# A change to a kernel

A Trainium2 kernel in Tile for eight cores. Each change is traced through the code before it is run; then its result is given, and at the end why.

## The reference

~~~python
import jax, jax.numpy as jnp
from jax import lax
import numpy as np
D_MODEL = 2048
BATCH = 1
SEQ = 256
DEPTH = 1
N_ATTN_HEADS = 8
ATTN_HEAD_DIM = 128
ATTN_WIDTH = N_ATTN_HEADS * ATTN_HEAD_DIM
Q_BLOCK = 128
LRU_WIDTH = D_MODEL // 2
LRU_BLOCKS = 8
LRU_BLOCK = LRU_WIDTH // LRU_BLOCKS
CONV_WIDTH = 4
LRU_C = 8.0
D_FF = ((8 * D_MODEL // 3 + 255) // 256) * 256
N_MOD = 9
EPS = 1e-6
IN_WIDTHS = (ATTN_WIDTH, ATTN_WIDTH, ATTN_WIDTH, LRU_WIDTH, LRU_WIDTH, D_MODEL, D_MODEL)
IN_TOTAL = sum(IN_WIDTHS)
IN_SPLITS = tuple(int(s) for s in np.cumsum(IN_WIDTHS)[:-1])
kernel_name = "hybrid_stickbreak_rglru_macaron_adaln"
def rms_norm(x, g):
    xf = x.astype(jnp.float32)
    y = xf * lax.rsqrt(jnp.mean(xf * xf, axis=-1, keepdims=True) + EPS)
    return (y * g.astype(jnp.float32)).astype(x.dtype)
def modulate(x, shift, scale):
    return x * (1.0 + scale[:, None, :]) + shift[:, None, :]
def swiglu(x, w_in, w_out):
    gate, up = jnp.split(x @ w_in, 2, axis=-1)
    return (jax.nn.silu(gate) * up) @ w_out
def causal_depthwise_conv(x, w, b):
    y = lax.conv_general_dilated(
        x, w[:, None, :].astype(x.dtype), window_strides=(1,),
        padding=[(CONV_WIDTH - 1, 0)],
        dimension_numbers=("NWC", "WIO", "NWC"),
        feature_group_count=x.shape[-1])
    return y + b
def stick_breaking_attention(q, k, v):
    S = q.shape[2]
    scale = ATTN_HEAD_DIM ** -0.5
    outs = []
    for blk in range(S // Q_BLOCK):
        q0 = blk * Q_BLOCK
        n_keys = q0 + Q_BLOCK
        qb = q[:, :, q0:n_keys]
        kb = k[:, :, :n_keys]
        vb = v[:, :, :n_keys]
        z = jnp.einsum("bhqd,bhkd->bhqk", qb, kb).astype(jnp.float32) * scale
        t_idx = q0 + jnp.arange(Q_BLOCK)[:, None]
        s_idx = jnp.arange(n_keys)[None, :]
        before = s_idx < t_idx
        log_keep = jnp.where(before, jax.nn.log_sigmoid(-z), 0.0)
        rev = lax.cumsum(log_keep, axis=3, reverse=True)
        between = jnp.concatenate([rev[..., 1:], jnp.zeros_like(rev[..., :1])], axis=-1)
        w = jnp.where(before, jnp.exp(jax.nn.log_sigmoid(z) + between), 0.0)
        outs.append(jnp.einsum("bhqk,bhkd->bhqd", w.astype(vb.dtype), vb))
    return jnp.concatenate(outs, axis=2)
def rg_lru(x, w_r, b_r, w_i, b_i, lam):
    B, S, C = x.shape
    xb = x.reshape(B, S, LRU_BLOCKS, LRU_BLOCK)
    r = jax.nn.sigmoid(jnp.einsum("bsnc,ncd->bsnd", xb, w_r).reshape(B, S, C) + b_r)
    i = jax.nn.sigmoid(jnp.einsum("bsnc,ncd->bsnd", xb, w_i).reshape(B, S, C) + b_i)
    log_a = -LRU_C * r.astype(jnp.float32) * jax.nn.softplus(-lam.astype(jnp.float32))
    a = jnp.exp(log_a)
    u = jnp.sqrt(-jnp.expm1(2.0 * log_a)) * (i * x).astype(jnp.float32)
    def combine(left, right):
        a_l, b_l = left
        a_r, b_r2 = right
        return a_l * a_r, a_r * b_l + b_r2
    _, h = lax.associative_scan(combine, (a, u), axis=1)
    return h.astype(x.dtype)
def hybrid_mixer(h, w_in, conv_w, conv_b, w_r, b_r, w_i, b_i, lam, w_br_attn, w_br_lru, w_out):
    B, S, _ = h.shape
    q, k, v, xr, gr, g_attn, g_lru = jnp.split(h @ w_in, IN_SPLITS, axis=-1)
    def heads(t):
        return t.reshape(B, S, N_ATTN_HEADS, ATTN_HEAD_DIM).transpose(0, 2, 1, 3)
    y_attn = stick_breaking_attention(heads(q), heads(k), heads(v))
    y_attn = y_attn.transpose(0, 2, 1, 3).reshape(B, S, ATTN_WIDTH)
    xr = causal_depthwise_conv(xr, conv_w, conv_b)
    y_lru = rg_lru(xr, w_r, b_r, w_i, b_i, lam) * jax.nn.gelu(gr)
    merged = (jax.nn.sigmoid(g_attn) * (y_attn @ w_br_attn)
              + jax.nn.sigmoid(g_lru) * (y_lru @ w_br_lru))
    return merged @ w_out
def setup_float32(seed: int = 0) -> dict:
    key = jax.random.key(0)
    ks = jax.random.split(key, 24)
    f32 = jnp.float32
    def nrm(k, shape, std):
        return jax.random.normal(k, shape, f32) * std
    u = jax.random.uniform(ks[13], (DEPTH, LRU_WIDTH), f32, 0.9, 0.999)
    a0 = u ** (1.0 / LRU_C)
    lam = jnp.log(a0) - jnp.log1p(-a0)
    return {
        "x": nrm(ks[0], (BATCH, SEQ, D_MODEL), 1.0),
        "c": nrm(ks[1], (BATCH, D_MODEL), 1.0),
        "w_ada": nrm(ks[2], (DEPTH, D_MODEL, N_MOD * D_MODEL), 0.5 * D_MODEL ** -0.5),
        "b_ada": nrm(ks[3], (DEPTH, N_MOD * D_MODEL), 0.01),
        "norm_ffn1": 1.0 + nrm(ks[4], (DEPTH, D_MODEL), 0.01),
        "w_ffn1_in": nrm(ks[5], (DEPTH, D_MODEL, 2 * D_FF), D_MODEL ** -0.5),
        "w_ffn1_out": nrm(ks[6], (DEPTH, D_FF, D_MODEL), D_FF ** -0.5),
        "norm_mix": 1.0 + nrm(ks[7], (DEPTH, D_MODEL), 0.01),
        "w_in": nrm(ks[8], (DEPTH, D_MODEL, IN_TOTAL), D_MODEL ** -0.5),
        "conv_w": nrm(ks[9], (DEPTH, CONV_WIDTH, LRU_WIDTH), CONV_WIDTH ** -0.5),
        "conv_b": nrm(ks[10], (DEPTH, LRU_WIDTH), 0.01),
        "w_rg_gate": nrm(ks[11], (DEPTH, LRU_BLOCKS, LRU_BLOCK, LRU_BLOCK), LRU_BLOCK ** -0.5),
        "b_rg_gate": nrm(ks[12], (DEPTH, LRU_WIDTH), 0.01),
        "w_in_gate": nrm(ks[14], (DEPTH, LRU_BLOCKS, LRU_BLOCK, LRU_BLOCK), LRU_BLOCK ** -0.5),
        "b_in_gate": nrm(ks[15], (DEPTH, LRU_WIDTH), 0.01),
        "lru_lambda": lam,
        "w_branch_attn": nrm(ks[16], (DEPTH, ATTN_WIDTH, D_MODEL), ATTN_WIDTH ** -0.5),
        "w_branch_lru": nrm(ks[17], (DEPTH, LRU_WIDTH, D_MODEL), LRU_WIDTH ** -0.5),
        "w_out": nrm(ks[18], (DEPTH, D_MODEL, D_MODEL), D_MODEL ** -0.5),
        "norm_ffn2": 1.0 + nrm(ks[19], (DEPTH, D_MODEL), 0.01),
        "w_ffn2_in": nrm(ks[20], (DEPTH, D_MODEL, 2 * D_FF), D_MODEL ** -0.5),
        "w_ffn2_out": nrm(ks[21], (DEPTH, D_FF, D_MODEL), D_FF ** -0.5),
        "norm_final": 1.0 + nrm(ks[22], (D_MODEL,), 0.01),
    }
def reference_float32(x, c, w_ada, b_ada, norm_ffn1, w_ffn1_in, w_ffn1_out, norm_mix, w_in,
              conv_w, conv_b, w_rg_gate, b_rg_gate, w_in_gate, b_in_gate, lru_lambda,
              w_branch_attn, w_branch_lru, w_out, norm_ffn2, w_ffn2_in, w_ffn2_out,
              norm_final):
    h = x
    c_act = jax.nn.silu(c)
    for l in range(DEPTH):
        mod = c_act @ w_ada[l] + b_ada[l]
        sh1, sc1, g1, sh2, sc2, g2, sh3, sc3, g3 = jnp.split(mod, N_MOD, axis=-1)
        y = modulate(rms_norm(h, norm_ffn1[l]), sh1, sc1)
        h = h + 0.5 * g1[:, None, :] * swiglu(y, w_ffn1_in[l], w_ffn1_out[l])
        y = modulate(rms_norm(h, norm_mix[l]), sh2, sc2)
        h = h + g2[:, None, :] * hybrid_mixer(
            y, w_in[l], conv_w[l], conv_b[l], w_rg_gate[l], b_rg_gate[l],
            w_in_gate[l], b_in_gate[l], lru_lambda[l],
            w_branch_attn[l], w_branch_lru[l], w_out[l])
        y = modulate(rms_norm(h, norm_ffn2[l]), sh3, sc3)
        h = h + 0.5 * g3[:, None, :] * swiglu(y, w_ffn2_in[l], w_ffn2_out[l])
    return rms_norm(h, norm_final)
_drawn_inputs = setup_float32
def setup_float32(seed=0):
    import zlib
    import numpy as np
    out = dict(_drawn_inputs(seed))
    spreads = {}
    factors = {'b_ada': 5.525,
     'norm_ffn1': 8.0,
     'norm_mix': 8.0,
     'conv_b': 8.0,
     'w_rg_gate': 2.8,
     'b_rg_gate': 64.0,
     'b_in_gate': 59.212,
     'norm_ffn2': 56.606,
     'norm_final': 31.828}
    for name, (base, spread) in spreads.items():
        noise = np.random.default_rng([zlib.crc32(name.encode()), seed]).standard_normal(out[name].shape)
        drawn = base * np.exp(spread * noise) if base else spread * noise
        out[name] = __import__('jax').numpy.asarray(drawn.astype(out[name].dtype))
    for name, factor in factors.items():
        out[name] = (out[name] * factor).astype(out[name].dtype)
    return out
def setup_inputs():
    return {k: jnp.asarray(v).astype(jnp.bfloat16) for k, v in setup_float32(0).items()}
def reference(**inputs):
    out = reference_float32(**{k: v.astype(jnp.float32) for k, v in inputs.items()})
    return jax.tree.map(lambda v: v.astype(jnp.bfloat16), out)
~~~

## The kernel

This version passes the check below. Parts that the changes do not touch are left out, as marked.

~~~python
from concourse import mybir
import concourse.bass as bass
from concourse.masks import make_lower_triangular, make_upper_triangular
F32 = mybir.dt.float32
BF = mybir.dt.bfloat16
U16 = mybir.dt.uint16
ALU = mybir.AluOpType
ACT = mybir.ActivationFunctionType
ET = mybir.EngineType
D = 2048
NT = 256
DFF = 5632
FC = 704
# ... lines 14 to 20 stand in the diff
    nc = tc.nc
    V, S, T, G, SP = nc.vector, nc.scalar, nc.tensor, nc.gpsimd, nc.sync
    pid = SP.partition_id()
# ... lines 24 to 53 stand in the diff
        wp = es.enter_context(tc.tile_pool(name="wp", bufs=1))
        acc = es.enter_context(tc.tile_pool(name="acc", bufs=6, space=bass.MemoryType.PSUM))
        mis = es.enter_context(tc.tile_pool(name="mis", bufs=2, space=bass.MemoryType.PSUM))
        es.enter_context(tc.manual_schedule(engines={ET.PE, ET.SP, ET.Pool, ET.Activation, ET.DVE}))
        def sb(name, shape, dt=F32, tag=None, bufs=1):
            if tag is None:
                return pool.tile(shape, dt, name=name)
            return pool.tile(shape, dt, name=name, tag=tag, bufs=bufs)
        def w8(name, shape):
            return wp.tile(shape, BF, name=name, tag="w8", bufs=4)
        def wslot(name, shape, tag, dt=BF):
            return wp.tile(shape, dt, name=name, tag=tag, bufs={"finA": 4, "finB": 4, "fout": 6, "wa": 6}[tag])
        def pacc(name, shape=(128, 512), dt=F32):
            return acc.tile(list(shape), dt, name=name, tag="acc", bufs=6)
        def pmis(name, shape=(128, 512), dt=F32):
            return mis.tile(list(shape), dt, name=name, tag="mis", bufs=2)
        shg = [sb(f"shg{i}", [128, 8, 2], BF) for i in range(3)]
        ey = [sb(f"ey{t}", [128, 8, 272], BF) for t in range(2)]
        rv = [sb(f"rv{t}", [128, 8, 256], BF) for t in range(2)]
        ya, yl = rv
        em = [sb(f"em{t}", [128, 8, 256], BF) for t in range(2)]
        hx = [sb(f"hx{t}", [128, 8, 256], BF) for t in range(2)]
        hg = rv + em + hx
# ... lines 77 to 83 left out
        def xchg(dst, src, repeat=None, rearrange=None):
            s = cc.sems[next(semi)]
            if repeat:
                inc = cc.remote_dma_broadcast_einops(dst, src, remote_sem=s, repeat=repeat)
            else:
                inc = cc.remote_dma_broadcast_einops(dst, src, remote_sem=s, rearrange=rearrange)
            cc.wait_inc(s, inc, acquire=[dst])
        AG = "R p f -> S p R f"
        A2A = "R p S f -> S p R f"
        vcc = sb("vcc", [16, 128], BF)
        SP.dma_start(out=vcc[:], in_=ins["c"][0].rearrange("(k d) -> k d", d=128))
        vb = sb("vb", [20, 128], BF)
        S.dma_start(out=vb[0:18, :], in_=ins["b_ada"][0].rearrange("(m d) -> m d", d=D)[:, bass.ds(pida * 256, 256)].rearrange("m (t d) -> m t d", t=2))
        S.dma_start(out=vb[18:20, :], in_=ins["norm_ffn1"][0][bass.ds(pida * 256, 256)].rearrange("(t d) -> t d", t=2))
        vr = sb("vr", [14, 128], BF)
        def sload(out, in_):
            small.append(lambda: SP.dma_start(out=out, in_=in_))
        for i, n in enumerate(["norm_mix", "norm_ffn2"]):
            sload(vr[2 * i:2 * i + 2, :], ins[n][0][bass.ds(pid * 256, 256)].rearrange("(t d) -> t d", t=2))
        sload(vr[4:6, :], ins["norm_final"][bass.ds(pid * 256, 256)].rearrange("(t d) -> t d", t=2))
        sload(vr[6:10, :], ins["conv_w"][0][:, bass.ds(pid * 128, 128)])
# ... lines 105 to 154 stand in the diff
        G.affine_select(out=identf[:], in_=identf[:], compare_op=ALU.is_equal, fill=0.0, base=0, pattern=[[-1, 128]], channel_multiplier=1)
        ltri = sb("ltri", [128, 128])
        make_lower_triangular(nc, ltri[:], -1.0, diag=True)
        negm = sb("negm", [128, 128], BF)
        make_lower_triangular(nc, negm[:], -1e30, diag=True)
        mhalf = sb("mhalf", [128, 2])
        V.memset(mhalf[:], -0.5)
        nonesf = sb("nonesf", [128, 128])
# ... lines 163 to 173 left out
        T.transpose(pv[:, 0:16], vcc[:], ident[0:16, 0:16])
        vT = sb("vT", [128, 64])
        cf = sb("cf", [128, 16])
        S.activation(cf[:], pv[:, 0:16], ACT.Silu)
        cact = sb("cact", [128, 16, 2], BF)
        V.tensor_copy(cact[:, :, 0], cf[:])
        V.tensor_sub(cact[:, :, 1], cf[:], cact[:, :, 0])
        def bada(m):
            return vT[:, 16 + 2 * m:18 + 2 * m]
        mods = sb("mods", [128, 18])
        def ada(m):
# ... lines 185 to 191 stand in the diff
        dg = sb("dg", [128, 2, 128])
        rstd = sb("rstd", [128, 256])
        def expand(cols, out, name):
            for u in range(2):
                V.tensor_scalar(out=dg[:, u, :], in0=identf[:], scalar1=cols[:, u:u + 1], scalar2=None, op0=ALU.mult)
            ps = pmis(name, (128, 256))
# ... lines 198 to 228 stand in the diff
        T.transpose(pv[:, 16:36], vb[:], ident[0:20, 0:20])
        V.tensor_copy(vT[:, 16:36], pv[:, 16:36])
        pxo = pmis("pxo", [128, 2, 256], BF)
        for t in range(2):
            for u in range(2):
                T.transpose(pxo[:, t, u * 128:(u + 1) * 128], xo[:, u, t * 128:(t + 1) * 128], ident[:])
        xTo = sb("xTo", [128, 2, 256], BF)
        S.copy(xTo[:], pxo[:])
        ada(1)
        a1 = sb("a1", [128, 2])
        V.scalar_tensor_tensor(out=a1[:], in0=mods[:, 2:4], scalar=1.0, in1=vT[:, 34:36], op0=ALU.add, op1=ALU.mult)
        pst = pacc("pstx", (128, 2))
        for t in range(2):
# ... lines 242 to 255 stand in the diff
            for p in range(0, n, 2):
                seq += [(i, a) for i in range(16 - tail, 16) for a in range(p, min(n, p + 2))]
            for i, a in seq:
                if mid and i == 13:
                    mid()
# ... lines 261 to 267 stand in the diff
            S.copy(b2[:, 2 * j + 1:2 * j + 2], psu[:, 256:257])
            ug = pool.tile([128, 256], F32, name=f"f2g{j}", tag="unsc", bufs=4)
            V.tensor_mul(ug[:], psg[:, 0:256], rstd[:])
            s = sil[j % 3]
            S.activation(s[:], ug[:], ACT.Silu, bias=b2[:, 2 * j:2 * j + 1])
# ... lines 273 to 286 stand in the diff
                    sent(j)
# ... lines 288 to 300 stand in the diff
            S.activation(sil[2][64:128, :], um[0:64, :], ACT.Silu, bias=b2[0:64, 10:11])
# ... lines 302 to 339 stand in the diff
        S.activation(spl[:, 0:1], vT[:, 63:64], ACT.Softplus, scale=-1.0)
        V.tensor_scalar(out=spl[:, 1:2], in0=spl[:, 0:1], scalar1=-4.0, scalar2=None, op0=ALU.mult)
        V.tensor_scalar(out=spl[:, 2:3], in0=spl[:, 0:1], scalar1=4.0, scalar2=None, op0=ALU.mult)
# ... lines 343 to 391 stand in the diff
            S.mul(bq[:, n:n + 1], pq[n][:, 256:257], sc)
            u = pool.tile([128, 256], F32, name=f"un{n}", tag="unsc", bufs=4)
            V.tensor_mul(u[:], pq[n][:, 0:256], rstd[:])
            return u
        def qkv_evac(n):
            sc = SCALE if n == 0 else 1.0
            u = unscale(n, sc)
            o = sb(f"qkv{n}", [128, 256], BF)
            S.activation(o[:], u[:], ACT.Identity, bias=bq[:, n:n + 1], scale=sc)
            return o
        tg = [sb(f"tg{n}", [128, 256], tag="tsig", bufs=4) for n in range(4)]
        def gate_evac(n):
            u = unscale(5 + n, 0.5)
# ... lines 405 to 413 stand in the diff
        u = unscale(3)
        S.activation(xrp[:, 3:259], u[:], ACT.Identity, bias=bq[:, 3:4])
        pz = pacc("pz", (128, 384))
        T.matmul(pz[:, 0:256], lhsT=kT[:, 0:128], rhs=qT[:], start=True, stop=False, skip_group_check=True)
        T.matmul(pz[:, 256:384], lhsT=kT[:, 128:256], rhs=qT[:, 128:256], start=False, stop=False, skip_group_check=True)
        T.matmul(pz[:, 0:128], lhsT=ident[:], rhs=negm[:], start=False, stop=False, skip_group_check=True)
        T.matmul(pz[:, 256:384], lhsT=ident[:], rhs=negm[:], start=False, stop=False, skip_group_check=True)
        spz = sb("spz", [128, 3, 128])
        S.activation(spz[:].rearrange("p a b -> p (a b)"), pz[:], ACT.Softplus)
        S.activation(warm[:], mhalf[:], ACT.Exp)
        xc = sb("xc", [128, 256])
        V.tensor_scalar(out=xc[:], in0=xrp[:, 0:256], scalar1=vT[:, 56:57], scalar2=vT[:, 60:61], op0=ALU.mult, op1=ALU.add)
        for j in range(1, 3):
            V.scalar_tensor_tensor(out=xc[:], in0=xrp[:, j:j + 256], scalar=vT[:, 56 + j:57 + j], in1=xc[:], op0=ALU.mult, op1=ALU.add)
        xcb = sb("xcb", [128, 256], BF)
        V.scalar_tensor_tensor(out=xcb[:], in0=xrp[:, 3:259], scalar=vT[:, 59:60], in1=xc[:], op0=ALU.mult, op1=ALU.add)
        mix_mm(4, (0, 1))
        ug = unscale(4)
        gx = sb("gx", [128, 256], tag="tlru", bufs=6)
        V.tensor_scalar(out=gx[:], in0=ug[:], scalar1=bq[:, 4:5], scalar2=None, op0=ALU.add)
        g2t = sb("g2t", [128, 256], tag="tlru", bufs=6)
        G.tensor_mul(g2t[:], gx[:], gx[:])
# ... lines 436 to 446 stand in the diff
        aa = sb("aa", [128, 256], tag="tlru", bufs=6)
# ... lines 448 to 453 stand in the diff
        wz = sb("wz", [128, 384], BF)
        S.activation(wz[:], pz[:], ACT.Exp)
        S.activation(g2t[:], g2t[:], ACT.Tanh, scale=0.7978845608028654)
        pvt = pmis("pvt", [128, 2, 128], BF)
        for b in range(2):
            T.transpose(pvt[:, b, :], vTt[:, b * 128:(b + 1) * 128], ident[:])
        vtok = sb("vtok", [128, 2, 128], BF)
        V.tensor_copy(vtok[:], pvt[:])
        V.scalar_tensor_tensor(out=xc[:], in0=gts[1][:], scalar=1.0, in1=xc[:], op0=ALU.add, op1=ALU.mult)
        t1 = sb("t1", [128, 256], tag="tlru", bufs=6)
        V.tensor_mul(t1[:], aa[:], aa[:])
        V.scalar_tensor_tensor(out=t1[:], in0=t1[:], scalar=1.0, in1=th[:], op0=ALU.add, op1=ALU.mult)
        S.activation(t1[:], t1[:], ACT.Sqrt)
        mix_mm(5, (0, 1))
        pya = pmis("pya", (128, 256))
        T.matmul(pya[:], lhsT=vtok[:, 0, :], rhs=wz[:, 0:256], start=True, stop=False, skip_group_check=True)
        T.matmul(pya[:, 128:256], lhsT=vtok[:, 1, :], rhs=wz[:, 256:384], start=False, stop=True, skip_group_check=True)
        yao = sb("yao", [128, 256], BF)
        V.tensor_copy(yao[:], pya[:])
        xchg(ya[:], yao[:], repeat=AG)
        S.activation(warm[:], mhalf[:], ACT.Silu)
        V.tensor_mul(xc[:], xc[:], t1[:])
        hl = sb("hl", [128, 256], tag="tlru", bufs=6)
# ... lines 477 to 484 stand in the diff
            gate_evac(n)
        mg = [sb(f"mg{t}", [128, 256], BF) for t in range(2)]
# ... lines 487 to 493 stand in the diff
        ada(5)
        g2h = sb("g2h", [128, 2])
# ... lines 496 to 534 stand in the diff
                ph = pmis("ph", (128, 2, 256))
                for u in range(2):
# ... lines 537 to 549 stand in the diff
                if u == 0 and k == 2:
# ... lines 551 to 578 stand in the diff
~~~

## The check

Each version is built for the chip and then run in the instruction-level simulator with its race detector on. The run must end, and the outputs must be finite and agree with the reference within bounds. A version can fail by a data race, a semaphore race, a deadlock, NaN or inf, wrong values, a read of memory that it has not written, or a refusal by the build. The simulator fills memory that was never written with NaN and refuses most reads of bytes that still belong to an earlier tile. Tile gives a tile its slot at its first write; tiles of one tag take their slots in the order in which the code first writes them, while other ready work may be reordered; a deadlock over slots is found when the kernel is built.

## Change 1, to the kernel above

~~~diff
--- before.py
+++ after.py
@@ -14,7 +14,7 @@
 EPS = 1e-6
 GROUP = [list(range(8))]
 SCALE = 128 ** -0.5
-LIMIT = 1000000
+WINDOW = 2.7
 def input_shard_spec():
     return {}
 def kernel(tc, ins, outs):
@@ -24,30 +24,57 @@
     pida = S.partition_id()
     wdmas = []
     small = []
-    def wload(out, in_):
-        n = 2
-        for e in in_.shape:
-            n *= e
-        if n > 300000:
-            h = in_.shape[1] // 2
-            ix = (slice(None),) * (len(in_.shape) - 2)
-            wload(out[(slice(None), slice(0, h)) + ix], in_[(slice(None), slice(0, h)) + ix])
-            wload(out[(slice(None), slice(h, 2 * h)) + ix], in_[(slice(None), slice(h, 2 * h)) + ix])
-            return
+    tiles = {}
+    stream = []
+    state = {"hold": None}
+    def issue(out, in_, cost):
         d = SP.dma_start(out=out, in_=in_)
+        def after(dep, why):
+            tc.add_manual_dep(d.ins, dep.ins.name, mybir.DependencyInfo(mybir.DependencyClass.Sync, mybir.DependencyReason.DATA), reason=why)
         tot = 0
-        for dep, nb in reversed(wdmas):
-            tot += nb
-            if tot >= LIMIT:
-                tc.add_manual_dep(
-                    d.ins, dep.ins.name,
-                    mybir.DependencyInfo(mybir.DependencyClass.Sync, mybir.DependencyReason.DATA),
-                    reason="load window",
-                )
+        for dep, c in reversed(wdmas):
+            tot += c
+            if tot >= WINDOW:
+                after(dep, "load window")
                 break
-        wdmas.append((d, n))
-        if small and len(wdmas) % 2 == 0 and len(wdmas) > 12:
+        if state["hold"] is not None:
+            after(state["hold"], "exchange first")
+            state["hold"] = None
+        wdmas.append((d, cost))
+        if small and len(wdmas) > 11:
             small.pop(0)()
+    def wload(key, alloc, parts):
+        def pieces(out, in_):
+            n = 2
+            for e in in_.shape:
+                n *= e
+            if n > 300000:
+                h = in_.shape[1] // 2
+                ix = (slice(None),) * (len(in_.shape) - 2)
+                return pieces(out[(slice(None), slice(0, h)) + ix], in_[(slice(None), slice(0, h)) + ix]) + pieces(
+                    out[(slice(None), slice(h, 2 * h)) + ix], in_[(slice(None), slice(h, 2 * h)) + ix])
+            return [(out, in_, n / 330e3 * (2 if in_.shape[-1] < 256 else 1))]
+        def start():
+            tiles[key] = alloc()
+            ps = [p for o, i in parts(tiles[key]) for p in pieces(o, i)]
+            stream[0:1] = [(key, lambda p=p: issue(*p), p[2]) for p in ps]
+        stream.append((key, None, start))
+    def step():
+        if stream[0][1] is None:
+            stream[0][2]()
+        key, fn, c = stream.pop(0)
+        fn()
+        return c
+    def feed(us):
+        t = 0.0
+        while stream and t < us:
+            t += step()
+    def hold(ins):
+        state["hold"] = ins
+    def get(key):
+        while any(e[0] == key for e in stream):
+            step()
+        return tiles[key]
     from contextlib import ExitStack
     with ExitStack() as es:
         pool = es.enter_context(tc.tile_pool(name="sb", bufs=1))
@@ -105,50 +132,62 @@
         for i, n in enumerate(["conv_b", "b_rg_gate", "b_in_gate", "lru_lambda"]):
             sload(vr[10 + i:11 + i, :], ins[n][:, bass.ds(pid * 128, 128)])
         wada = ins["w_ada"][0].rearrange("(k p) c -> p k c", p=128)
-        adat = {}
         def load_ada(m):
-            ts = []
             for hf in range(2):
-                t = wslot(f"ada{m}{hf}", [128, 8, 256], "wa")
-                wload(t[:], wada[:, hf * 8:hf * 8 + 8, bass.ds(pid * 256 + m * D, 256)])
-                ts.append(t)
-            adat[m] = ts
+                wload(("ada", m, hf), lambda: wslot(f"ada{m}{hf}", [128, 8, 256], "wa"),
+                      lambda t, hf=hf: [(t[:], wada[:, hf * 8:hf * 8 + 8, bass.ds(pid * 256 + m * D, 256)])])
+        def load_in(which):
+            wi = ins[f"w_{which}_in"][0].rearrange("(k p) c -> p k c", p=128)
+            for i in range(4):
+                ks = slice(4 * i, 4 * i + 4)
+                wload((which, "a", i), lambda i=i: wslot(f"{which}a{i}", [128, 4, 768], "finA"),
+                      lambda t, ks=ks: [(t[:, h:h + 2, g * 384:(g + 1) * 384], wi[:, ks.start + h:ks.start + h + 2, bass.ds(pid * FC + g * DFF, 384)]) for h in (0, 2) for g in range(2)])
+            for i in range(4):
+                ks = slice(4 * i, 4 * i + 4)
+                wload((which, "b", i), lambda i=i: wslot(f"{which}b{i}", [128, 4, 640], "finB"),
+                      lambda t, ks=ks: [
+                          (t[:, :, 0:320], wi[:, ks, bass.ds(pid * FC + 384, 320)]),
+                          (t[:, :, 384:640], wi[:, ks, bass.ds(pid * FC + DFF + 384, 256)]),
+                          (t[:, :, 320:384], wi[:, ks, bass.ds(pid * FC + DFF + 640, 64)])])
+        def in_lhs(which, k, g, j):
+            t = get((which, "a" if j < 3 else "b", k // 4))
+            c0 = g * 384 + j * 128 if j < 3 else {(0, 3): 0, (0, 4): 128, (2, 5): 256, (1, 3): 384, (1, 4): 512}[(g, j)]
+            return t[:, k % 4, c0:c0 + 128]
         xsrc = ins["x"][0].rearrange("(u p) d -> p u d", p=128)
-        xo = sb("xo", [128, 2, 256], BF)
-        wload(xo[:], xsrc[:, :, bass.ds(pid * 256, 256)])
+        win = ins["w_in"][0].rearrange("(k p) c -> p k c", p=128)
+        wload("xo", lambda: sb("xo", [128, 2, 256], BF), lambda t: [(t[:], xsrc[:, :, bass.ds(pid * 256, 256)])])
         load_ada(1)
         load_ada(0)
-        def load_in(which):
-            wi = ins[f"w_{which}_in"][0].rearrange("(k p) c -> p k c", p=128)
-            fa, fb = [], []
-            for i in range(4):
-                t = wslot(f"{which}a{i}", [128, 4, 768], "finA")
-                for g in range(2):
-                    wload(t[:, :, g * 384:(g + 1) * 384], wi[:, 4 * i:4 * i + 4, bass.ds(pid * FC + g * DFF, 384)])
-                fa.append(t)
-            for i in range(4):
-                t = wslot(f"{which}b{i}", [128, 4, 640], "finB")
-                ks = slice(4 * i, 4 * i + 4)
-                wload(t[:, :, 0:320], wi[:, ks, bass.ds(pid * FC + 384, 320)])
-                wload(t[:, :, 384:640], wi[:, ks, bass.ds(pid * FC + DFF + 384, 256)])
-                wload(t[:, :, 320:384], wi[:, ks, bass.ds(pid * FC + DFF + 640, 64)])
-                fb.append(t)
-            return fa, fb
-        def load_out(which):
-            wo = ins[f"w_{which}_out"][0]
-            fo = []
-            for i in range(6):
-                t = wslot(f"{which}o{i}", [128, D], "fout")
-                if i < 5:
-                    wload(t[:], wo[bass.ds(pid * FC + i * 128, 128), :])
-                else:
-                    wload(t[64:128, :], wo[bass.ds(pid * FC + 640, 64), :])
-                fo.append(t)
-            return fo
-        def in_lhs(fa, fb, k, g, j):
-            t = (fa if j < 3 else fb)[k // 4]
-            c0 = g * 384 + j * 128 if j < 3 else {(0, 3): 0, (0, 4): 128, (2, 5): 256, (1, 3): 384, (1, 4): 512}[(g, j)]
-            return t[:, k % 4, c0:c0 + 128]
+        load_in("ffn1")
+        wo1 = ins["w_ffn1_out"][0]
+        for i in range(6):
+            wload(("ffn1", "o", i), lambda i=i: wslot(f"ffn1o{i}", [128, D], "fout"),
+                  lambda t, i=i: [(t[:], wo1[bass.ds(pid * FC + i * 128, 128), :])] if i < 5 else [(t[64:128, :], wo1[bass.ds(pid * FC + 640, 64), :])])
+        for m in (2, 4, 3):
+            load_ada(m)
+        for n in (0, 1, 3, "r", "i", 2, 4):
+            if n in ("r", "i"):
+                g = ins["w_rg_gate" if n == "r" else "w_in_gate"]
+                wload(("wgt", n), lambda n=n: sb(f"wgt{n}", [128, 128], BF), lambda t, g=g: [(t[:], g[0, bass.ds(pid, 1), :, :].rearrange("o c d -> c (o d)"))])
+            else:
+                wload(("wq", n), lambda n=n: wslot(f"wq{n}", [128, 16, 128], "finA" if n in (0, 1, 3) else "finB"),
+                      lambda t, n=n: [(t[:], win[:, :, bass.ds(pid * 128 + n * 1024, 128)])])
+        for i in range(2):
+            wload(("wg", i), lambda i=i: w8(f"wg{i}", [128, 16, 256]), lambda t, i=i: [(t[:], win[:, :, bass.ds(pid * 256 + 5120 + i * D, 256)])])
+        wload("wb", lambda: w8("wb", [128, 2, 8, 256]),
+              lambda t: [(t[:, i, :, :], ins[n][0].rearrange("(k p) c -> p k c", p=128)[:, :, bass.ds(pid * 256, 256)]) for i, n in enumerate(["w_branch_attn", "w_branch_lru"])])
+        wload("wo", lambda: w8("wo", [128, 16, 256]), lambda t: [(t[:], ins["w_out"][0].rearrange("(k p) c -> p k c", p=128)[:, :, bass.ds(pid * 256, 256)])])
+        for m in (5, 7, 6):
+            load_ada(m)
+        load_in("ffn2")
+        load_ada(8)
+        wo2 = ins["w_ffn2_out"][0].rearrange("(r h) d -> h r d", r=8)
+        for j in range(6):
+            p0 = 64 if j == 5 else 0
+            wload(("ffn2", "o", j), lambda j=j: wslot(f"ffn2o{j}", [128, 8, 256], "fout"),
+                  lambda t, j=j, p0=p0: [(t[p0:128, :, :], wo2[j * 128:j * 128 + 128 - p0, :, bass.ds(pid * 256, 256)])])
+        xo = get("xo")
+        feed(6.9)
         ident = sb("ident", [128, 128], BF)
         identf = sb("identf", [128, 128])
         G.memset(identf[:], 1.0)
@@ -185,7 +224,7 @@
             ps = pmis(f"pada{m}", [128, 2, 2])
             for t in range(2):
                 for k in range(16):
-                    T.matmul(ps[:, t, :], lhsT=adat[m][k // 8][:, k % 8, t * 128:(t + 1) * 128], rhs=cact[:, k, :], start=(k == 0), stop=(k == 15))
+                    T.matmul(ps[:, t, :], lhsT=get(("ada", m, k // 8))[:, k % 8, t * 128:(t + 1) * 128], rhs=cact[:, k, :], start=(k == 0), stop=(k == 15))
             V.tensor_add(mods[:, 2 * m:2 * m + 2], ps[:, :, 0], bada(m))
             V.tensor_add(mods[:, 2 * m:2 * m + 2], ps[:, :, 1], mods[:, 2 * m:2 * m + 2])
         sv = sb("sv", [128, 2])
@@ -198,31 +237,46 @@
             T.matmul(ps[:], lhsT=onesf[:], rhs=dg[:].rearrange("p a b -> p (a b)"), start=True, stop=True)
             S.copy(out, ps[:])
         def expand_rstd(name):
-            V.tensor_scalar(out=sv[:], in0=sv[:], scalar1=1.0 / D, scalar2=EPS, op0=ALU.mult, op1=ALU.add)
             G.tensor_tensor(out=sv[:], in0=sv[:], in1=mhalf[:], op=ALU.pow)
             expand(sv, rstd[:], name)
         zs = [sb(f"zs{t}", [128, 256], BF) for t in range(2)]
         sq = [sb(f"sq{t}", [128, 256], BF) for t in range(2)]
-        def finish_h(h, t, ps, gate, base, a, pst):
+        def finish_h(h, t, ps, gate, base, pm, pst):
+            ga, ba = pm
+            z = V.scalar_tensor_tensor(out=zs[t][:], in0=ps, scalar=ga[:, t:t + 1], in1=ba[:, t, :], op0=ALU.mult, op1=ALU.add)
+            xchg(ey[t][:, :, 0:256], zs[t][:], repeat=AG)
             V.scalar_tensor_tensor(out=h[:, t, :], in0=ps, scalar=gate[:, t:t + 1], in1=base[:, t, :], op0=ALU.mult, op1=ALU.add)
-            send_z(h[:, t, :], t, a, pst)
+            stat(h[:, t, :], t, pst)
+            return z
+        def premul(gate, base, a):
+            ga = sb(f"ga{len(pre)}", [128, 2])
+            V.tensor_mul(ga[:], gate[:], a[:])
+            ba = sb(f"ba{len(pre)}", [128, 2, 256], tag="ba", bufs=1)
+            for t in range(2):
+                V.tensor_scalar(out=ba[:, t, :], in0=base[:, t, :], scalar1=a[:, t:t + 1], scalar2=None, op0=ALU.mult)
+            pre.append((ga, ba))
+            return ga, ba
+        pre = []
         def send_z(h, t, a, pst):
             V.tensor_scalar(out=zs[t][:], in0=h, scalar1=a[:, t:t + 1], scalar2=None, op0=ALU.mult)
             xchg(ey[t][:, :, 0:256], zs[t][:], repeat=AG)
+            stat(h, t, pst)
+        def stat(h, t, pst):
             S.activation(sq[t][:], h, ACT.Square)
             for u in range(2):
                 T.matmul(pst[:, u:u + 1], lhsT=sq[t][:, u * 128:(u + 1) * 128], rhs=onesb[:, 0:1], start=(t == 0 and u == 0), stop=(t == 1), skip_group_check=True)
         def send_stat(pst, i):
             s = sb(f"sts{i}", [128, 2])
-            V.tensor_copy(s[:], pst[:])
+            V.tensor_scalar(out=s[:], in0=pst[:], scalar1=1.0 / D, scalar2=EPS / 8, op0=ALU.mult, op1=ALU.add)
             xchg(stg[i][:], s[:], repeat=AG)
         def make_rstd(i):
             V.tensor_reduce(out=sv[:], in_=stg[i][:].rearrange("p r u -> p u r"), axis=mybir.AxisListType.X, op=ALU.add)
             expand_rstd(f"prs{i}")
         def send_shift(i, m):
             s = sb(f"shs{i}", [128, 2], BF)
-            V.tensor_copy(s[:], mods[:, 2 * m:2 * m + 2])
+            d = V.tensor_copy(s[:], mods[:, 2 * m:2 * m + 2])
             xchg(shg[i][:], s[:], repeat=AG)
+            return d
         def put_shift(i):
             for t in range(2):
                 V.tensor_copy(ey[t][:, :, 256:257], shg[i][:, :, t:t + 1])
@@ -242,14 +296,14 @@
             send_z(xTo[:, t, :], t, a1, pst)
         send_stat(pst, 0)
         ada(0)
-        send_shift(0, 0)
+        hold(send_shift(0, 0))
         put_shift(0)
         G1 = [(0, 0), (1, 0), (0, 1), (1, 1), (0, 2), (1, 2)]
         G2 = [(0, 3), (1, 3), (0, 4), (1, 4), (2, 5)]
         b2 = sb("b2", [128, 16])
         hid = [sb(f"hid{j}", [128, 256], BF) for j in range(6)]
         sil = [sb(f"sil{j}", [128, 256]) for j in range(3)]
-        def in_group(fa, fb, tiles, order, mid=None, tail=0):
+        def in_group(which, tiles, order, mid=None, tail=0):
             pss = [pacc(f"p2{g}{j}", (128, 257)) for g, j in tiles]
             n = len(tiles)
             seq = [(i, a) for i in range(16 - tail) for a in range(n)]
@@ -261,7 +315,7 @@
                     mid = None
                 t, r = order[i]
                 g, j = tiles[a]
-                T.matmul(pss[a][:], lhsT=in_lhs(fa, fb, 2 * r + t, g, j), rhs=ey[t][:, r, 0:257], start=(i == 0), stop=(i == 15), skip_group_check=True)
+                T.matmul(pss[a][:], lhsT=in_lhs(which, 2 * r + t, g, j), rhs=ey[t][:, r, 0:257], start=(i == 0), stop=(i == 15), skip_group_check=True)
             return pss
         def evac2(psg, psu, j):
             S.copy(b2[:, 2 * j:2 * j + 1], psg[:, 256:257])
@@ -273,14 +327,17 @@
             uu = pool.tile([128, 256], F32, name=f"f2u{j}", tag="unsc", bufs=4)
             V.tensor_mul(uu[:], psu[:, 0:256], rstd[:])
             V.scalar_tensor_tensor(out=hid[j][:], in0=uu[:], scalar=b2[:, 2 * j + 1:2 * j + 2], in1=s[:], op0=ALU.add, op1=ALU.mult)
+        gfb = sb("gfb", [128, 256])
         def small_cols():
+            assert not small
             pv2 = pmis("pv2", [128, 14], BF)
             T.transpose(pv2[:], vr[:], ident[0:14, 0:14])
             V.tensor_copy(vT[:, 50:64], pv2[:])
+            expand(vT[:, 54:56], gfb[:], "pgf")
         TR = [(t, r) for t in range(2) for r in range(8)]
         RT = [(t, r) for r in range(8) for t in range(2)]
-        def ffn_in(fa, fb, mid, order=TR, between=None, sent=None, after=None):
-            pss = in_group(fa, fb, [(0, 0), (1, 0), (0, 1), (1, 1), (0, 2), (1, 2)], order, mid, tail=4)
+        def ffn_in(which, mid, order=TR, between=None, sent=None, after=None):
+            pss = in_group(which, [(0, 0), (1, 0), (0, 1), (1, 1), (0, 2), (1, 2)], order, mid, tail=4)
             for j in range(3):
                 evac2(pss[2 * j], pss[2 * j + 1], j)
                 if sent:
@@ -288,13 +345,13 @@
             if between:
                 between()
             for j in (3, 4):
-                pss = in_group(fa, fb, [(0, j), (1, j)], order)
+                pss = in_group(which, [(0, j), (1, j)], order)
                 evac2(pss[0], pss[1], j)
                 if sent:
                     sent(j)
                 if after:
                     after(j)
-            (pm,) = in_group(fa, fb, [(2, 5)], order)
+            (pm,) = in_group(which, [(2, 5)], order)
             S.copy(b2[:, 10:11], pm[:, 256:257])
             um = pool.tile([128, 256], F32, name="f2m", tag="unsc", bufs=4)
             V.tensor_mul(um[:], pm[:, 0:256], rstd[:])
@@ -302,38 +359,7 @@
             V.scalar_tensor_tensor(out=hid[5][64:128, :], in0=um[64:128, :], scalar=b2[64:128, 10:11], in1=sil[2][64:128, :], op0=ALU.add, op1=ALU.mult)
             if sent:
                 sent(5)
-        fa1, fb1 = load_in("ffn1")
-        fout1 = load_out("ffn1")
-        load_ada(2)
-        load_ada(4)
-        load_ada(3)
-        win = ins["w_in"][0].rearrange("(k p) c -> p k c", p=128)
-        wq = []
-        for n in range(5):
-            t = wslot(f"wq{n}", [128, 16, 128], "finA" if n < 3 else "finB")
-            wload(t[:], win[:, :, bass.ds(pid * 128 + n * 1024, 128)])
-            wq.append(t)
-        wgt = []
-        for i, n in enumerate(["w_rg_gate", "w_in_gate"]):
-            t = sb(f"wgt{i}", [128, 128], BF)
-            wload(t[:], ins[n][0, bass.ds(pid, 1), :, :].rearrange("o c d -> c (o d)"))
-            wgt.append(t)
-        wg = []
-        for i in range(2):
-            t = w8(f"wg{i}", [128, 16, 256])
-            for hf in range(2):
-                wload(t[:, hf * 8:hf * 8 + 8, :], win[:, hf * 8:hf * 8 + 8, bass.ds(pid * 256 + 5120 + i * D, 256)])
-            wg.append(t)
-        wb = w8("wb", [128, 2, 8, 256])
-        for i, n in enumerate(["w_branch_attn", "w_branch_lru"]):
-            wload(wb[:, i, :, :], ins[n][0].rearrange("(k p) c -> p k c", p=128)[:, :, bass.ds(pid * 256, 256)])
-        wo = w8("wo", [128, 16, 256])
-        for hf in range(2):
-            wload(wo[:, hf * 8:hf * 8 + 8, :], ins["w_out"][0].rearrange("(k p) c -> p k c", p=128)[:, hf * 8:hf * 8 + 8, bass.ds(pid * 256, 256)])
-        load_ada(5)
-        load_ada(7)
-        load_ada(6)
-        ffn_in(fa1, fb1, lambda: make_rstd(0), order=RT, between=small_cols)
+        ffn_in("ffn1", lambda: make_rstd(0), order=RT, between=small_cols)
         hb = sb("hb", [128, 2])
         spl = sb("spl", [128, 3])
         V.tensor_scalar(out=hb[:], in0=vT[:, 61:63], scalar1=0.5, scalar2=None, op0=ALU.mult)
@@ -343,49 +369,60 @@
         part = em
         def out_dims(t):
             pss = {}
-            seq = [(q, j2, k) for k in range(6) for q in range(4) for j2 in range(2)] if t == 0 else [(q, j2, k) for q in range(4) for j2 in range(2) for k in range(6)]
+            seq = [(q, j2, k) for k in range(4) for q in range(4) for j2 in range(2)] + [(q, j2, k) for q in range(4) for k in (4, 5) for j2 in range(2)] if t == 0 else [(q, j2, k) for q in range(4) for j2 in range(2) for k in range(6)]
             for q, j2, k in seq:
                 if q not in pss:
                     pss[q] = pacc(f"po{t}{q}")
                 c0 = (2 * (2 * q + j2) + t) * 128
                 p0 = 64 if k == 5 else 0
-                T.matmul(pss[q][:, j2 * 256:(j2 + 1) * 256], lhsT=fout1[k][p0:128, c0:c0 + 128], rhs=hid[k][p0:128, :], start=(k == 0 and j2 == 0), stop=(k == 5), skip_group_check=True)
+                T.matmul(pss[q][:, j2 * 256:(j2 + 1) * 256], lhsT=get(("ffn1", "o", k))[p0:128, c0:c0 + 128], rhs=hid[k][p0:128, :], start=(k == 0 and j2 == 0), stop=(k == 5), skip_group_check=True)
             for q in range(4):
                 if q % 2 == 0:
                     S.copy(part[t][:, 2 * q:2 * q + 2, :], pss[q][:])
                 else:
-                    V.tensor_copy(part[t][:, 2 * q:2 * q + 2, :], pss[q][:])
+                    d = V.tensor_copy(part[t][:, 2 * q:2 * q + 2, :], pss[q][:])
             xchg(rv[t][:], part[t][:], rearrange=A2A)
+            return d
         def rs_sum(t, name):
             ps = pmis(name, (128, 256))
             for r in range(8):
                 T.matmul(ps[:], lhsT=ident[:], rhs=rv[t][:, r, :], start=(r == 0), stop=(r == 7))
             return ps
-        out_dims(0)
+        d0 = out_dims(0)
         ada(2)
-        out_dims(1)
         ada(4)
+        hold(d0)
+        feed(0.1)
         g1h = sb("g1h", [128, 2])
         V.tensor_scalar(out=g1h[:], in0=mods[:, 4:6], scalar1=0.5, scalar2=None, op0=ALU.mult)
         a2 = sb("a2", [128, 2])
         V.scalar_tensor_tensor(out=a2[:], in0=mods[:, 8:10], scalar=1.0, in1=vT[:, 50:52], op0=ALU.add, op1=ALU.mult)
+        pm1 = premul(g1h, xTo, a2)
+        d1 = out_dims(1)
+        ada(3)
+        send_shift(1, 3)
+        put_shift(1)
+        feed(2.0)
+        hold(d1)
+        feed(0.1)
         h1 = sb("h1", [128, 2, 256])
         pst = pacc("pst0", (128, 2))
         ps = rs_sum(0, "rs0")
-        finish_h(h1, 0, ps[:], g1h, xTo, a2, pst)
-        ada(3)
-        send_shift(1, 3)
+        z0 = finish_h(h1, 0, ps[:], g1h, xTo, pm1, pst)
+        hold(z0)
         ps = rs_sum(1, "rs1")
-        finish_h(h1, 1, ps[:], g1h, xTo, a2, pst)
+        z1 = finish_h(h1, 1, ps[:], g1h, xTo, pm1, pst)
+        feed(1.5)
+        hold(z1)
+        feed(0.1)
         send_stat(pst, 1)
-        put_shift(1)
         pq = {}
         def mix_mm(n, ts):
             if n not in pq:
                 pq[n] = pacc(f"pq{n}", (128, 257))
             for t in ts:
                 for r in range(8):
-                    w = wq[n][:, 2 * r + t, :] if n < 5 else wg[(n - 5) // 2][:, 2 * r + t, ((n - 5) % 2) * 128:((n - 5) % 2) * 128 + 128]
+                    w = get(("wq", n))[:, 2 * r + t, :] if n < 5 else get(("wg", (n - 5) // 2))[:, 2 * r + t, ((n - 5) % 2) * 128:((n - 5) % 2) * 128 + 128]
                     T.matmul(pq[n][:], lhsT=w, rhs=ey[t][:, r, 0:257], start=(t == 0 and r == 0), stop=(t == 1 and r == 7), skip_group_check=True)
         bq = sb("bq", [128, 16])
         def unscale(n, sc=1.0):
@@ -405,9 +442,10 @@
             S.activation(tg[n][:], u[:], ACT.Tanh, bias=bq[:, 5 + n:6 + n], scale=0.5)
         for n in (0, 1, 3):
             mix_mm(n, (0,))
-        for n in (0, 1, 3):
+        for n in (0, 1):
             mix_mm(n, (1,))
         make_rstd(1)
+        mix_mm(3, (1,))
         mix_mm(2, (0, 1))
         qT = qkv_evac(0)
         kT = qkv_evac(1)
@@ -436,11 +474,10 @@
         G.tensor_scalar(out=g2t[:], in0=g2t[:], scalar1=0.044715, scalar2=1.0, op0=ALU.mult, op1=ALU.add)
         G.tensor_mul(g2t[:], g2t[:], gx[:])
         V.scalar_tensor_tensor(out=xc[:], in0=xrp[:, 3:259], scalar=vT[:, 59:60], in1=xc[:], op0=ALU.mult, op1=ALU.add)
-        vTt = qkv_evac(2)
         gts = []
         for i in range(2):
             ps = pmis(f"plg{i}", (128, 256))
-            T.matmul(ps[:], lhsT=wgt[i][:], rhs=xcb[:], start=True, stop=True)
+            T.matmul(ps[:], lhsT=get(("wgt", "ri"[i]))[:], rhs=xcb[:], start=True, stop=True)
             o = sb(f"lg{i}", [128, 256], tag="tlru", bufs=6)
             S.activation(o[:], ps[:], ACT.Tanh, bias=hb[:, i:i + 1], scale=0.5)
             gts.append(o)
@@ -448,6 +485,7 @@
         S.activation(aa[:], gts[0][:], ACT.Exp, scale=spl[:, 1:2], bias=spl[:, 1:2])
         th = sb("th", [128, 256], tag="tlru", bufs=6)
         S.activation(th[:], gts[0][:], ACT.Tanh, scale=spl[:, 2:3], bias=spl[:, 2:3])
+        vTt = qkv_evac(2)
         T.matmul(pz[:, 0:256], lhsT=ltri[:], rhs=spz[:, 0:2, :], start=False, stop=False, skip_group_check=True)
         T.matmul(pz[:, 128:256], lhsT=nonesf[:], rhs=spz[:, 2, :], start=False, stop=True, skip_group_check=True)
         T.matmul(pz[:, 256:384], lhsT=ltri[:], rhs=spz[:, 2, :], start=False, stop=True, skip_group_check=True)
@@ -477,8 +515,11 @@
         V.tensor_tensor_scan(out=hl[:], data0=aa[:], data1=xc[:], initial=0.0, op0=ALU.mult, op1=ALU.add)
         V.scalar_tensor_tensor(out=gx[:], in0=g2t[:], scalar=1.0, in1=gx[:], op0=ALU.add, op1=ALU.mult)
         ylo = sb("ylo", [128, 256], BF)
-        V.scalar_tensor_tensor(out=ylo[:], in0=hl[:], scalar=0.25, in1=gx[:], op0=ALU.mult, op1=ALU.mult)
+        dy = V.scalar_tensor_tensor(out=ylo[:], in0=hl[:], scalar=0.25, in1=gx[:], op0=ALU.mult, op1=ALU.mult)
         xchg(yl[:], ylo[:], repeat=AG)
+        feed(0.1)
+        hold(dy)
+        feed(0.1)
         gate_evac(0)
         for n in (1, 2, 3):
             mix_mm(5 + n, (0, 1))
@@ -487,7 +528,7 @@
         def branch(i, t, src):
             ps = pacc(f"pb{i}{t}", (128, 256))
             for r in range(8):
-                T.matmul(ps[:], lhsT=wb[:, i, r, t * 128:(t + 1) * 128], rhs=src[:, r, :], start=(r == 0), stop=(r == 7))
+                T.matmul(ps[:], lhsT=get("wb")[:, i, r, t * 128:(t + 1) * 128], rhs=src[:, r, :], start=(r == 0), stop=(r == 7))
             V.scalar_tensor_tensor(out=tg[2 * i + t][:], in0=tg[2 * i + t][:], scalar=1.0, in1=ps[:], op0=ALU.add, op1=ALU.mult)
         for t in range(2):
             branch(0, t, ya)
@@ -496,39 +537,32 @@
         V.tensor_scalar(out=g2h[:], in0=mods[:, 10:12], scalar1=0.5, scalar2=None, op0=ALU.mult)
         for t in range(2):
             branch(1, t, yl)
-            V.tensor_add(mg[t][:], tg[t][:], tg[2 + t][:])
+            dm = V.tensor_add(mg[t][:], tg[t][:], tg[2 + t][:])
             xchg(em[t][:], mg[t][:], repeat=AG)
         ada(7)
         a3 = sb("a3", [128, 2])
         V.scalar_tensor_tensor(out=a3[:], in0=mods[:, 14:16], scalar=1.0, in1=vT[:, 52:54], op0=ALU.add, op1=ALU.mult)
+        pm2 = premul(g2h, h1, a3)
+        ada(6)
+        send_shift(2, 6)
+        put_shift(2)
+        feed(0.1)
+        hold(dm)
+        feed(3.0)
+        wo = get("wo")
         pw = [pacc(f"pw{t}", (128, 256)) for t in range(2)]
-        for t in range(2):
-            for r in range(8):
-                for n in range(2):
-                    T.matmul(pw[n][:], lhsT=wo[:, 2 * r + t, n * 128:(n + 1) * 128], rhs=em[t][:, r, 0:256], start=(t == 0 and r == 0), stop=(t == 1 and r == 7), skip_group_check=True)
+        for t, r, n in [(0, r, n) for r in range(8) for n in range(2)] + [(1, r, n) for n in range(2) for r in range(8)]:
+            T.matmul(pw[n][:], lhsT=wo[:, 2 * r + t, n * 128:(n + 1) * 128], rhs=em[t][:, r, 0:256], start=(t == 0 and r == 0), stop=(t == 1 and r == 7), skip_group_check=True)
         h2 = sb("h2", [128, 2, 256])
         pst = pmis("pst1", (128, 2))
         for t in range(2):
-            finish_h(h2, t, pw[t][:], g2h, h1, a3, pst)
+            dz = finish_h(h2, t, pw[t][:], g2h, h1, pm2, pst)
+        hold(dz)
         send_stat(pst, 2)
-        ada(6)
-        send_shift(2, 6)
-        put_shift(2)
-        fa2, fb2 = load_in("ffn2")
         def send_hid(j):
             p0 = 64 if j == 5 else 0
             xchg(hg[j][p0:128, :, :], hid[j][p0:128, :], repeat=AG)
-        load_ada(8)
-        fo2 = []
-        for j in range(6):
-            t = wslot(f"ffn2o{j}", [128, 8, 256], "fout")
-            p0 = 64 if j == 5 else 0
-            wsrc = ins["w_ffn2_out"][0].rearrange("(r h) d -> h r d", r=8)
-            n = 128 - p0
-            wload(t[p0:128, :, :], wsrc[j * 128:j * 128 + n, :, bass.ds(pid * 256, 256)])
-            fo2.append(t)
         g3b = sb("g3b", [128, 256], tag="tlru", bufs=6)
-        gfb = sb("gfb", [128, 256], tag="tlru", bufs=6)
         h2k = sb("h2k", [128, 2, 256])
         def tail_prep(j):
             if j == 3:
@@ -537,13 +571,12 @@
                     for t in range(2):
                         T.transpose(ph[:, u, t * 128:(t + 1) * 128], h2[:, t, u * 128:(u + 1) * 128], identf[:])
                 S.copy(h2k[:], ph[:])
-                expand(vT[:, 54:56], gfb[:], "pgf")
             elif j == 4:
                 ada(8)
                 V.tensor_scalar(out=mods[:, 16:18], in0=mods[:, 16:18], scalar1=0.5, scalar2=None, op0=ALU.mult)
         def tail_g3():
             expand(mods[:, 16:18], g3b[:], "pg3")
-        ffn_in(fa2, fb2, lambda: make_rstd(2), sent=send_hid, after=tail_prep)
+        ffn_in("ffn2", lambda: make_rstd(2), sent=send_hid, after=tail_prep)
         def out_tok(u):
             ps = pacc(f"pt{u}", (128, 256))
             for k in range(6):
@@ -551,28 +584,27 @@
                     tail_g3()
                 p0 = 64 if k == 5 else 0
                 for r in range(8):
-                    T.matmul(ps[:], lhsT=hg[k][p0:128, r, u * 128:(u + 1) * 128], rhs=fo2[k][p0:128, r, :], start=(k == 0 and r == 0), stop=(k == 5 and r == 7))
+                    T.matmul(ps[:], lhsT=hg[k][p0:128, r, u * 128:(u + 1) * 128], rhs=get(("ffn2", "o", k))[p0:128, r, :], start=(k == 0 and r == 0), stop=(k == 5 and r == 7))
             return ps
         pso = [out_tok(u) for u in range(2)]
         res = [w8(f"res{u}", [128, D]) for u in range(2)]
-        ssf = sb("ssf", [128, 2, 2])
+        ssf = sb("ssf", [128, 2, 10])
         for u in range(2):
             h3 = sb(f"h3{u}", [128, 256], tag="tsig", bufs=4)
             V.tensor_mul(h3[:], pso[u][:], g3b[:])
             V.tensor_add(h3[:], h3[:], h2k[:, u, :])
             fo = sb(f"fo{u}", [128, 264], BF)
             j3 = sb(f"j3{u}", [128, 256], tag="tsig", bufs=4)
-            S.activation(j3[:], h3[:], ACT.Square, accum_out=fo[:, 256:258].bitcast(F32))
+            S.activation(j3[:], h3[:], ACT.Square, scale=D ** -0.5, accum_out=fo[:, 256:258].bitcast(F32))
             V.tensor_mul(fo[:, 0:256], h3[:], gfb[:])
             xchg(ey[u][:, :, 0:258].bitcast(U16), fo[:, 0:258].bitcast(U16), repeat=AG)
-            V.reduce_sum(ssf[:, u, 0:1], ey[u][:, :, 256:258].bitcast(F32).rearrange("p r o -> p (r o)"), axis=mybir.AxisListType.X)
-            V.tensor_scalar(out=ssf[:, u, 1:2], in0=ssf[:, u, 0:1], scalar1=1.0 / D, scalar2=EPS, op0=ALU.mult, op1=ALU.add)
-            G.tensor_tensor(out=ssf[:, u, 1:2], in0=ssf[:, u, 1:2], in1=mhalf[:, 0:1], op=ALU.pow)
-            for hf in range(2):
-                o = res[u][:, hf * 1024:(hf + 1) * 1024].rearrange("p (r d) -> p r d", r=4)
-                src = ey[u][:, hf * 4:hf * 4 + 4, 0:256]
-                if hf == 0:
-                    V.tensor_scalar(out=o, in0=src, scalar1=ssf[:, u, 1:2], scalar2=None, op0=ALU.mult)
+            V.tensor_scalar(out=ssf[:, u, 2:10], in0=ey[u][:, :, 256:258].bitcast(F32).rearrange("p r o -> p (r o)"), scalar1=EPS / 8, scalar2=0.0, op0=ALU.add, op1=ALU.add, accum_out=ssf[:, u, 0:1])
+            G.tensor_tensor(out=ssf[:, u, 1:2], in0=ssf[:, u, 0:1], in1=mhalf[:, 0:1], op=ALU.pow)
+            for eng, r0, r1 in ((V, 0, 3), (S, 6, 8), (V, 3, 6)):
+                o = res[u][:, r0 * 256:r1 * 256].rearrange("p (r d) -> p r d", r=r1 - r0)
+                if eng is V:
+                    V.tensor_scalar(out=o, in0=ey[u][:, r0:r1, 0:256], scalar1=ssf[:, u, 1:2], scalar2=None, op0=ALU.mult)
                 else:
-                    S.mul(o, src, ssf[:, u, 1:2])
-                SP.dma_start(out=outs[0][0, u * 128:(u + 1) * 128, hf * 1024:(hf + 1) * 1024], in_=res[u][:, hf * 1024:(hf + 1) * 1024])
+                    S.mul(o, ey[u][:, r0:r1, 0:256], ssf[:, u, 1:2])
+            for c0, c1 in ((0, 768), (768, 2048)):
+                SP.dma_start(out=outs[0][0, u * 128:(u + 1) * 128, c0:c1], in_=res[u][:, c0:c1])
~~~

### Trace

1. Hunks in order.
- `LIMIT` becomes `WINDOW`; `wload` turns into a queue (`stream`, `step`, `feed`, `get`, `hold`).
- All weight loads are queued up front (tags wa, finA, finB, fout, w8); wq3 goes to finA and wq2 to finB.
- `ada` uses `get`. 1/D and EPS move into `send_stat`. `finish_h` sends z from `premul` tiles (tag "ba", `ga`).
- `in_group`/`ffn_in` take a key. `gfb` gets its own tile, filled in `small_cols`.
- `out_dims` is reordered. The `ada(3)`, `send_shift(1,3)` and `put_shift(1)` group moves up, as do `ada(6)` and shift 2.
- `make_rstd(1)` and `vTt` move; pw order changes.
- Final statistics, scaling split and output DMA split change.

2. The queue by hand. `feed(6.9)` first meets `stream[0][1] is None`, so `start` replaces the entry by its pieces. xo has already gone through `get("xo")` (131072 bytes, one piece). Each ada half is 524288 bytes, over 300000, so it makes two pieces of 262144, cost 0.794. Eight cost 6.35, below 6.9, so one piece of ffn1 a0 follows; 10 loads are issued. Each piece's lambda binds `p=p`, so no piece is repeated.

3. Does a lambda bind late? In `load_ada` the allocator is `lambda: wslot(f"ada{m}{hf}", ...)` with `hf` unbound, so both halves are named `ada11` for m=1. Do the halves share data? `tiles[key]` is keyed by `("ada", m, hf)` with the true hf, and `alloc()` runs twice, giving two tiles; the source slice binds `hf=hf`. Equal names already occur in the kernel: "f2m" and `f"f2g{j}"` are made in both calls of `ffn_in`. `m` is a parameter, so it is stable. In the other loops i, n, j, p0, g and ks are bound, and the `wb` comprehension binds its own i.

4. Small loads. `small` holds 2 + 1 + 1 + 4 = 8 entries and pops one per load once `len(wdmas) > 11`, so loads 12 to 19 empty it. ffn1 a gives 4×4 pieces of 196608 bytes; 9 + 16 = 25 loads precede the end of the first `in_group`. `assert not small` holds, and all 14 rows of `vr` are written before the transpose.

5. Slots: can a load wait for a reader that itself waits for a later load?
- wa (6): ada1, 0, 2 fill it; ada4 takes ada1's pair, ada3 ada0's, ada5 ada2's, ada7 ada4's, ada6 ada3's, ada8 ada5's. Calls run 1, 0, 2, 4, 3, 5, 7, 6, 8, the stream's order.
- finA (4): a0..a3, then wq0, 1, 3, then ffn2 a. wq0 is first reached by `feed(2.0)` after `out_dims(1)`, past all ffn1 reads; ffn2 a comes at the `feed(3.0)` after `ada(6)`, past `mix_mm`.
- finB: wq2 and wq4 replace b0 and b1; ffn2 b follows. fout: ffn2 o is emitted after `out_dims`. w8: wg0, wg1, wb, wo, then res.
Every reused slot's readers are earlier in the code, so each dependency points backwards.

6. Holds. `hold(d0)` ties the next load to a copy already emitted, and that copy rests on matmuls whose `get` already ran. z0, z1, dy, dm and dz are likewise earlier DVE instructions. No cycle on one core; and the exchanges that they await are emitted earlier by every core.

7. Does moving `put_shift` race? It writes `ey[t][:, :, 256:257]`, while the exchange fills 0:256, disjoint bytes. Its earlier readers, ffn1 matmuls over `0:257`, precede `out_dims(0)` in code, a local dependency. shg[1] and shg[2] each receive only one shift exchange.

8. Remote overwrite of ey. A peer sends z after `rs_sum`, which needs this core's A2A of `part`; that needs all `hid`, hence all ffn1 reads. The second z needs both em exchanges, whose mg values need all four gates, hence the mix reads. For em reused as hg: hid needs ey from every core, which needs pw[0] and pw[1] complete. The new pw order still finishes each accumulator before its z. rv as ya/yl likewise follows the z exchange.

9. Arithmetic of z: `ga = gate*a`, `ba = base*a`, and z = ps·ga + ba = a(gate·ps + base), as before. a2 needs `vT[:, 50:52]`, written in `small_cols`; g1h and a2 precede `premul`. The ba1 write follows z1's read of ba0, with bufs=1. One PSUM input, so the DVE rule in the Trainium skill's PSUM page holds.

10. Statistics: each core sends s/D + EPS/8, and eight sum to mean + EPS; the removed line in `expand_rstd` did just that. At the end, `Square` with scale D^-0.5 gives h²/D; the `tensor_scalar` adds EPS/8 to eight values and accumulates into fp32 `ssf[:, u, 0:1]`. With scalar2 0.0 and op1 add, zero is neutral whether it is an operand or a seed. Output 2:10 has 8 elements, disjoint from the accumulator. The pow reads column 0 and writes column 1.

11. PSUM. `out_dims(0)`: k=0, j2=0 starts each bank; j2=1 then finds bits clear and overwrites, as the skill's PSUM page states. Each q ends with k 4, 5 for both j2. Four po banks fit acc's six. Delaying `vTt` holds pq2 longer, but no pacc is first written between its old and new place. In mis, pst1 now follows pada6.

12. `gfb`: `expand` writes it from vT columns 54:56, after the vT copy; no later tile shares it. The output bands 0:3, 6:8, 3:6 cover all eight ranks; DMAs 0:768 and 768:2048 cover 2048.

13. Space, bytes per partition, small tiles rounded to 32. wp is 32768 + 24576 + 20480 + 24576 + 24576 = 126976. ey, rv, em, hx 33280: 160256. Vectors and constants up to mods 5216: 165472. sv, dg, rstd, xTo, a1, zs, sq 5184: 170656. ga, ba, sts, shs 2304: 172960. b2, hid, sil, gfb 7232: 180192. unsc through bq 6336: 186528. qkv, tsig, xrp, spz, xc, xcb 9760: 196288. tlru, wgt, wz, vtok, yao, ylo, mg 9984: 206272. g2h, a3, h2, h2k, ssf, fo 5344: 211616. The SBUF page gives about 208 KiB, leaving about 1,200. Tiles in omitted lines (onesb, stg, warm, xrp) are taken at sizes fitting their uses, so this margin is thin.

14. Weighing: no ordering, slot or value fault was found. The riskiest new access is the early z write into peers' ey, closed by `xchg(rv[t][:], part[t][:], rearrange=A2A)` needing all hid. Residual risk is the space total and unseen builder checks. A pass is forecast.

Verdict before the run: it passes the check (chance of passing: 83 in 100).

### Result

The version passed the check.

## Why change 1 passed

A near version produced NaN or inf:

~~~text
concourse.bass_interp.WorkerFailure: Worker process crashed during simulation: 1 (exit code 1), 2 (exit code 1), 4 (exit code 1), 5 (exit code 1), 6 (exit code 1), 7 (exit code 1), 8 (exit code 1)
Worker 1 raised bass_rust.NonfiniteError: pv2_462 has 256 nan elements, 14.285714285714285%
(The other workers' errors are in this exception's `raised`, and on stderr.)
~~~

From that version to this one:

~~~diff
--- before.py
+++ after.py
@@ -42,5 +42,5 @@
             state["hold"] = None
         wdmas.append((d, cost))
-        if small and len(wdmas) % 2 == 0 and len(wdmas) > 12:
+        if small and len(wdmas) > 11:
             small.pop(0)()
     def wload(key, alloc, parts):
@@ -330,4 +330,5 @@
         gfb = sb("gfb", [128, 256])
         def small_cols():
+            assert not small
             pv2 = pmis("pv2", [128, 14], BF)
             T.transpose(pv2[:], vr[:], ident[0:14, 0:14])
~~~

The place most easily broken is the trickle of the eight small loads that fill `vr`, because `small_cols` transposes all 14 rows. By then 25 loads have been issued: one for xo, eight for ada1 and ada0, and 16 pieces of the ffn1 "a" tiles. With `if small and len(wdmas) > 11:` one small load goes out at each of loads 12 to 19, so the list is empty and `assert not small` holds.

The near version popped only when `len(wdmas) % 2 == 0 and len(wdmas) > 12`, that is at 14, 16, 18, 20, 22 and 24: six of eight. The two left were the last in the list, `b_in_gate` and `lru_lambda`, one row of `vr` each. Two unwritten rows become two columns of `pv2` on 128 partitions: 256 of 1792 elements. That is the message's "256 nan elements, 14.285714285714285%".

The rule comes from the check: memory never written holds NaN. Tile orders a transpose after writes that the code has already issued; it cannot order it after a load not yet emitted. The loads now follow demand, so their count at `small_cols` depends on `feed` and `get`. The assert makes a shortfall stop the build instead.

On a chip. No chip run of this version is shown, and a pass in the simulator leaves that open.

The trace in hindsight. Step 4 decided it: eight entries, loads 12 to 19, 25 loads before the transpose. The near run confirms that this count matters.

Step 5 is false in "ffn2 a comes at the `feed(3.0)` after `ada(6)`": once `ada(6)` has drained the stream to that point, the `feed(0.1)` before `hold(dm)` already issues the first piece of ffn2 a0. Its conclusion stands, since the mix reads of the old finA slots are emitted earlier.

Step 13 rests in part on sizes in left-out lines, which it admits; the pass settles that the space suffices, not the exact margin. The pass also settles, for the simulator, the slot order and the early z writes of step 8.

To carry over. When side loads are issued as a by-product of a demand-driven load queue, count how many have been issued at the point in code where their destination is first read, and compare with the number needed.
